# A change to a kernel

A Trainium2 kernel in raw Bass. Each change is traced through the code before it is run; then its result is given, and at the end why.

## The inputs

From the reference program:

~~~python
D_MODEL = 2048
BATCH = 1
SEQ = 256
DEPTH = 2
HEAD_DIM = 128
MIX_WIDTH = 2048
Q_BLOCK = 128
ROPE_THETA = 10000.0
EPS = 1e-6
MASKED = -1e30
FORCED = 1e9
NSA_HEADS = 8
NSA_KV_GROUPS = 2
NSA_CMP_LEN = 32
NSA_CMP_STRIDE = 16
NSA_CMP_HIDDEN = 256
NSA_SEL_LEN = 64
NSA_SEL_TOPN = 16
NSA_WINDOW = 512
DIFF_HEADS = 4
DIFF_QK_DIM = 64
DIFF_V_DIM = 128
DSA_HEADS = 12
DSA_KV_HEADS = 4
IDX_HEADS = 16
IDX_DIM = 64
DSA_TOPK_MAX = 256
MEM_HEADS = 4
MEM_LEN = 256
EVEN_SPLITS = (
    NSA_HEADS * HEAD_DIM,
    6 * NSA_KV_GROUPS * HEAD_DIM,
    NSA_HEADS * 3,
    NSA_HEADS * HEAD_DIM,
    DIFF_HEADS * 2 * DIFF_QK_DIM,
    DIFF_HEADS * 2 * DIFF_QK_DIM,
    DIFF_HEADS * DIFF_V_DIM,
    DIFF_HEADS * DIFF_V_DIM,
    MEM_HEADS * HEAD_DIM,
    MEM_HEADS * HEAD_DIM,
)
EVEN_IN = sum(EVEN_SPLITS)
ODD_IN = sum(ODD_SPLITS)
DEPTH_2 = 1
POOL_WIDTH = 1024
POOL_WINDOWS = (2, 4, 8, 16)
POOL_GROUPS = len(POOL_WINDOWS)
POOL_GROUP = POOL_WIDTH // POOL_GROUPS
def setup_inputs(seed=0):
    out = dict(first_inputs(seed))
    for name, value in second_inputs(seed + 1).items():
        if name != "x":
            out[name + "_2"] = value
    return out
def setup_inputs(seed=0):
    import zlib
    import numpy as np
    out = dict(_drawn_inputs(seed))
    spreads = {}
    factors = {'norm_gain': 3.049,
     'mem_norm_gain': 8.0,
     'mem_qk_gain': 8.0,
     'nsa_qk_gain': 8.0,
     'diff_qk_gain': 5.539,
     'diff_lambda': 7.103,
     'diff_subln_gain': 6.381,
     'dsa_qk_gain': 8.0,
     'g_mix_2': 4.806,
     'g_cross_2': 8.0,
     'g_mem_2': 8.0,
     'g_ffn_2': 64.0,
     'g_final_2': 7.839}
    for name, (base, spread) in spreads.items():
        noise = np.random.default_rng([zlib.crc32(name.encode()), seed]).standard_normal(out[name].shape)
        drawn = base * np.exp(spread * noise) if base else spread * noise
        out[name] = __import__('jax').numpy.asarray(drawn.astype(out[name].dtype))
    for name, factor in factors.items():
        out[name] = (out[name] * factor).astype(out[name].dtype)
    return out
~~~

## The kernel

This version passes the check below. Parts that the changes do not touch are left out, as marked.

~~~python
import math
from contextlib import ExitStack
import concourse.bass as bass
from concourse import mybir
import numpy as np
F32 = mybir.dt.float32
F32R = mybir.dt.float32r
BF16 = mybir.dt.bfloat16
I32 = mybir.dt.int32
U32 = mybir.dt.uint32
ALU = mybir.AluOpType
ACT = mybir.ActivationFunctionType
AX = mybir.AxisListType.X
P = 128
D = 2048
S = 256
# ... lines 17 to 33 left out
def tables():
# ... lines 35 to 46 left out
    out["rope64"] = tiled(rot(t, 32, 10000.0))
# ... lines 48 to 51 left out
    inv2 = (f(500000.0) ** (-np.arange(0, 32, 2, dtype=f) / f(32))).astype(f)
    out["inv2"] = np.tile(inv2[None], (P, 1))
# ... lines 54 to 59 left out
    count = (causal & (dist <= 128)).astype(f) + (causal & (dist % 4 == 0)) + (causal & (dist % 16 == 0))
    out["dil_count"] = tiled(count.astype(f))
    out["dil_mask"] = tiled(np.where(count > 0, 0.0, MASKED).astype(f))
# ... lines 63 to 84 left out
def build_in(nc, A, out, ctx):
# ... lines 86 to 89 left out
    ps = ctx.enter_context(nc.psum_tensor("ps", [P, 8, 512], F32))
# ... lines 91 to 128 left out
    both = sem("both")
# ... lines 130 to 138 left out
    turn_act = sem("turn_act")
    turn_dve = sem("turn_dve")
# ... lines 141 to 154 left out
    late_in = sem("late_in")
# ... lines 156 to 229 left out
    class OutGemm:
        def __init__(self, w, parts, columns):
            self.first, self.parts = len(items) // 4, parts
            self.act0, self.dve0 = evacs[-1]
            self.steps = [[(j, c, j == part[0], j == part[-1]) for c in cols for j in part]
                          for part, cols in zip(parts, columns)]
# ... lines 236 to 243 left out
    MK, MV = [W(8192, 4, S), W(15520, 4, S)], [W(6144, NT, 512), W(16544, NT, 512)]
# ... lines 245 to 264 left out
    g_out = [None, None]
    g_memkv[0] = Gemm(part("mem_w_kv", 0), 0, 1024, ("split2", MKV, MV[0]))
# ... lines 267 to 278 left out
    g_out[0] = OutGemm(part("w_out", 0), ((2, 3), (0, 1)), ((0, 1, 2, 3), (2, 3, 0, 1)))
# ... lines 280 to 283 left out
    g_out[1] = OutGemm(part("w_out", 1), ((3,), (0, 1, 2)), ((0, 1, 2, 3), (3, 0, 1, 2)))
# ... lines 285 to 289 left out
    MIXT, WPOOL, POOLM = W(12288, 8, S), W(14336, 8, S), W(16384, 8, S)
# ... lines 291 to 314 left out
    u_first = [n_static + QTR * order.index(("U", q)) for q in range(PARTS)]
    v_first = [n_static + QTR * order.index(("V", q)) for q in range(PARTS)]
# ... lines 317 to 319 left out
    turn_counts = [(0, 0)]
    class Turn:
        def __init__(self, blocks, split=False, dve_only=False):
            self.first, self.blocks, self.split = len(turn_counts) - 1, blocks, split
            for b, (_, outs) in enumerate(blocks):
                a, d = turn_counts[-1]
                n = len(outs)
                if split:
                    turn_counts.append((a + n, d + n))
                elif (self.first + b) % 2 == 0 and not dve_only:
                    turn_counts.append((a + n, d))
                else:
                    turn_counts.append((a, d + n))
# ... lines 333 to 371 left out
    plan = {}
    plan["mem0"] = row_turn(Y, G_MEM)
    plan["x0"] = row_turn(x, G_X0)
    plan["mk0"] = head_turn(heads_of(MKV, 0, 4), MK[0])
    plan["mk1"] = head_turn(heads_of(MKV1, 0, 4), MK1)
    plan["mq0"] = head_turn(heads_of(M_PROJ, 0, 4), MQT[0])
    def mem_units(l):
        return plain_units(4, lambda h: MQT[l][:, h], lambda h: MK[l][:, h],
                           lambda h: (lambda c_: MV[l][:, c_, h * DH:(h + 1) * DH]),
# ... lines 381 to 429 left out
    plan["y0b"] = row_turn(Y, None, (0, 1))
    plan["x1"] = row_turn(x, G_X1, (2, 3, 0, 1))
# ... lines 432 to 447 left out
    plan["y1b"] = row_turn(Y, None, (0, 1, 2))
    plan["x2"] = row_turn(x, G_MIX, (3, 0, 1, 2))
# ... lines 450 to 466 left out
    plan["x4"] = row_turn(Y, G_FFN)
# ... lines 468 to 518 left out
    mk_kept = nc.dram_tensor("mk_kept", (P, 4, S), F32, kind="Internal").ap()
    mv_kept = nc.dram_tensor("mv_kept", (P, NT, 512), F32, kind="Internal").ap()
# ... lines 521 to 532 left out
    posi = sb("posi", [P, NT], I32)
    inv2 = sb("inv2", [P, 16])
# ... lines 535 to 575 left out
    class Steps:
# ... lines 577 to 607 left out
        def pair(self):
            self.pairs += 1
            self.eng.drain().then_inc(both, 1)
            self.eng.wait_ge(both, 2 * self.pairs)
        def hand(self):
            self.eng.drain().then_inc(handed, 1)
        def take(self):
            self.hands += 1
            self.eng.wait_ge(handed, self.hands)
        def side(self, program, n):
            if program is not None:
                self.slot = n - self.base
                next(program, None)
        def rest(self, program):
            self.slot = 10 ** 6
            for _ in program:
                pass
    @block.tensor
    def _(pe):
        st = Steps(pe, None)
        turns = {}
        def turn_pair(name):
            if name not in turns:
                turns[name] = [turn_steps(plan[name]), 0]
            steps, pair = turns[name]
            if name == "mem0":
                pe.wait_ge(mem_half, 32)
                if pair >= 2:
                    pe.wait_ge(mem_in, 32)
            if name == "x0":
                pe.wait_ge(x_in, 32)
            if name == "mem2":
                pe.wait_ge(mem_in, 64)
            if name == "y0a" and pair == 0:
                pe.wait_ge(o_used, plan["ab"].first + len(plan["ab"].units))
            if name == "y0a" and pair == 0 or name == "y0b" and pair == 0:
                st.take()
            if name in ("x1", "x2"):
                pe.wait_ge(evac_dve, g_out[name == "x2"].dve0 + 4 + pair + 1)
            if name == "x3":
# ... lines 648 to 660 stand in the diff
                        c = 4 * order[j] + k
                        for t in range(NT):
                            o = ps[:, 2 * par + t, 0:width]
# ... lines 664 to 671 stand in the diff
                        turn_pair(turned)
                    if turning and j in turning[1]:
                        turn_pair(turning[0])
                    if side is not None:
                        st.side(side, 4 * (g.first + i) + j)
            def emptied(i):
                if not isinstance(i, int) or g.dve0 + i - 1 > 0:
                    if not g.adds:
                        pe.wait_ge(evac_act, i + (g.act0 - 1))
                    pe.wait_ge(evac_dve, i + (g.dve0 - 1))
            pairs = n_full // 2 if n_full >= 4 and side is None and not turned and not turning else 0
            if pairs:
                first = 0
                if g.dve0 < 3:
                    first = 1
                    for i in range(2):
                        emptied(i)
                        group(i, i, g.step)
                with pe.Fori(first, pairs) as r:
                    for q in range(2):
                        emptied(2 * r + q)
                        group(2 * r + q, q, g.step)
            for i in range(2 * pairs, len(g.widths)):
                emptied(i)
                group(i, i, g.widths[i], turned if i == 0 else None, turning if i == len(g.widths) - 1 else None,
                      g.order if i == 0 else (0, 1, 2, 3))
        def out_part(g, p, rows=None, ahead=0, turning=None, side=None):
            first, sum0, steps = g.part(p)
            for _ in range(ahead):
                turn_pair(rows)
            n_sum = sum0
            for m, (j, c, begins, ends) in enumerate(steps):
                n = first + m
# ... lines 705 to 712 stand in the diff
                for k in range(4):
                    for t in range(NT):
# ... lines 715 to 722 stand in the diff
                if ahead and m == 0 and len(g.parts[p]) > ahead:
                    turn_pair(rows)
                if turning and m in turning[1]:
                    turn_pair(turning[0])
                st.side(side, n)
        def turn(T):
            for _ in turn_steps(T):
                pass
        def turn_steps(T):
            for b, (srcs, outs) in enumerate(T.blocks):
                n = T.first + b
                if n >= 4:
                    a, d = turn_counts[n - 3]
                    if a:
                        pe.wait_ge(turn_act, a)
                    if d:
                        pe.wait_ge(turn_dve, d)
                for i, s in enumerate(srcs):
                    rows, w = s.shape[0], s.shape[-1]
                    mm = pe.transpose(ps[0:w, 4 + n % 4, i * P:i * P + rows], s, ident[0:rows, 0:rows])
                mm.then_inc(turn_ready, 1)
                if b % 2 == 1:
                    yield
        def scores(n):
            u = units[n]
            w = u["nk"] * P
            if n >= u["banks"]:
                pe.wait_ge(p_ready, n - u["banks"] + 1)
            for i in range(2):
                o = ps[:, u["bank"], i * w:(i + 1) * w]
                if u["mask"] is not None:
                    pe.matmul(o, identb[:], u["mask"][:, u["tile"], 0:w], start=(i == 0), stop=False,
                              skip_group_check=True)
                    mm = pe.matmul(o, u["q"][i], u["k"][i][:, 0:w], start=False, stop=True, skip_group_check=True)
                else:
                    mm = pe.matmul(o, u["q"][i], u["k"][i][:, 0:w], start=(i == 0), stop=True,
                                   skip_group_check=True)
            mm.then_inc(s_ready, 1)
        reworked = [0]
        def attend(T):
# ... lines 763 to 804 left out
        def turned(T):
            a, d = turn_counts[T.first + len(T.blocks)]
            pe.wait_ge(turn_act, a)
            pe.wait_ge(turn_dve, d)
# ... lines 809 to 818 left out
        def memory_side(l):
# ... lines 820 to 823 left out
            turned(plan[f"mq{l}"])
# ... lines 825 to 849 left out
        def first_side():
# ... lines 851 to 861 left out
            turned(plan["bk"])
# ... lines 863 to 867 left out
            turned(plan["cht"])
# ... lines 869 to 905 left out
        def pool_side():
# ... lines 907 to 910 left out
            for c in range(8):
                for s in range(NT):
                    pe.matmul(ps[:, 4 + c // 2, (c % 2) * S:(c % 2 + 1) * S], D_PROJ[:, s, c * P:(c + 1) * P],
                              POOLM[:, 4 * s + c // 2], start=(s == 0), stop=(s == NT - 1))
# ... lines 915 to 928 left out
        def index_side():
# ... lines 930 to 936 left out
            turned(plan["ik"])
# ... lines 938 to 950 left out
        gemm(g_memkv[0], turned="mem0")
        gemm(g_memkv[1], turning=("x0", (0, 1, 2)))
        side = keys_side()
        st.begin(g_m[0])
        gemm(g_m[0], side, turned="x0")
        st.rest(side)
        side = first_side()
# ... lines 958 to 962 left out
        gemm(g_gz, side, turning=("y0a", (2, 3)))
        out_part(g_out[0], 0, rows="y0a", side=side)
        st.rest(side)
        turned(plan["ak"])
        pe.wait_ge(evac_dve, g_out[0].dve0 + 4)
        for r, _ in enumerate(attend_steps(plan["as"])):
            compressed(r)
        out_part(g_out[0], 1, rows="y0b", ahead=2, turning=("x1", (3, 5, 6)))
        gemm(g_m[1], turned="x1")
        side = index_side()
# ... lines 973 to 975 left out
        gemm(g_cz, side, turning=("y1a", (3,)))
        out_part(g_out[1], 0, rows="y1a", side=side)
# ... lines 978 to 984 left out
        out_part(g_out[1], 1, rows="y1b", ahead=2, turning=("x2", (5, 9, 10)))
        side = pool_side()
        st.begin(g_in2)
        gemm(g_in2, side, turned="x2")
        st.rest(side)
        st.meet()
        for g in range(4):
            for e in range(2):
                for c in range(2):
                    mm = pe.matmul(ps[:, 4 + g, e * S:(e + 1) * S], WPOOL[:, 2 * g + c, e * P:(e + 1) * P],
                                   MIXT[:, 2 * g + c], start=(c == 0), stop=(c == 1))
            mm.then_inc(mix_ready, 1)
        side = dilated_side()
        st.begin(g_out2)
        out_part(g_out2, 0, side=side)
        st.rest(side)
        st.meet()
        out_part(g_out2, 1, rows="y2", ahead=2, turning=("mem2", (3, 5, 6)))
        gemm(g_xk, turned="mem2")
        gemm(g_xv, turning=("x3", (0, 1, 2)))
        side = cross_side()
        st.begin(g_xq)
        gemm(g_xq, side, turned="x3")
# ... lines 1008 to 1013 left out
        turn(plan["y3"])
        st.meet()
        for j in range(4):
            n = 4 * co_first + j
            pe.wait_ge(lo_done, n + 1)
            for t in range(NT):
                o = ps[:, 2 * (j % 2) + t, :]
                if j >= 2 and t == 0:
                    pe.wait_ge(evac_dve, co_dve0 + j - 1)
                for k in range(4):
                    hi, lo = hT_hi[:, k, t * P:(t + 1) * P], hT_lo[:, k, t * P:(t + 1) * P]
                    wh, wl = w_hi[:, n % RAW, k * 512:(k + 1) * 512], w_lo[:, n % RAW, k * 512:(k + 1) * 512]
                    pe.matmul(o, hi, wh, start=(k == 0), stop=False)
                    pe.matmul(o, hi, wl, start=False, stop=False)
                    mm = pe.matmul(o, lo, wh, start=False, stop=(k == 3))
            mm.then_inc(item_used, 1)
        def scaled_pair(q):
            pe.wait_ge(rows_act, q + 1)
            pe.wait_ge(rows_dve, q + 1)
            turn_pair("x4")
        pe.wait_ge(evac_dve, co_dve0 + 4)
        scaled_pair(0)
        scaled_pair(1)
        def key_scores(g):
            if g == 0:
                turned(plan["sk"])
            pe.wait_ge(evac_act, pq_act0 + g + 1)
            pe.wait_ge(evac_dve, pq_dve0 + g + 1)
            if g >= 2:
                pe.wait_ge(key_act, g - 1)
                pe.wait_ge(key_dve, g - 1)
            for t in range(NT):
                for i in range(4):
                    c = 4 * g + i
                    mm = pe.matmul(ps[:, 4 + (2 * g + t) % 4, i * P:(i + 1) * P], PQT[:, c, t * P:(t + 1) * P],
                                   SKT[:, c % 2], start=True, stop=True)
                mm.then_inc(key_ready, 1)
        for g in range(4):
            if g >= 2:
                pe.wait_ge(evac_act, pq_act0 + g - 1)
                pe.wait_ge(evac_dve, pq_dve0 + g - 1)
# ... lines 1055 to 1063 stand in the diff
                        first = j + k == 0 and c % 2 == 0
                        last = j == 3 and k == 3
                        kc = 4 * j + k
                        pe.matmul(o, w_hi[:, n % RAW, a:a + P], hT_hi[:, kc], start=first, stop=False,
                                  skip_group_check=True)
                        pe.matmul(o, w_hi[:, n % RAW, a:a + P], hT_lo[:, kc], start=False, stop=False,
                                  skip_group_check=True)
                        mm = pe.matmul(o, w_lo[:, n % RAW, a:a + P], hT_hi[:, kc], start=False, stop=last,
                                       skip_group_check=True)
                mm.then_inc(item_used, 1)
                if g == 0 and j < 2:
                    scaled_pair(j + 2)
                if g == 0 and j == 2:
                    turn(plan["sk"])
                if j == 2 and g > 0:
                    key_scores(g - 1)
        key_scores(3)
        st.meet()
        def activations(i, s, q):
            e = u_first[q] - n_static + 4 * i + s
            pe.wait_ge(lo_done, 4 * i + (u_first[q] + s + 1))
            pe.wait_ge(sums_done, 4 * i + (q * QTR + s + 1))
            both_parts = ps[:, s % 2, 0:2 * SD].rearrange("p (n t) -> p n t", n=2)
            for k0 in range(0, KC, 2):
                for k in (k0, k0 + 1):
                    pe.matmul(both_parts, hi_e[:, e % 3, k * P:(k + 1) * P], hT[:, k, :, 0:SD], start=(k == 0),
                              stop=False, skip_group_check=True)
                for k in (k0, k0 + 1):
                    mm = pe.matmul(ps[:, s % 2, 0:SD], lo_e[:, e % 5, k * P:(k + 1) * P], hT_hi[:, k, 0:SD],
                                   start=False, stop=(k == KC - 1), skip_group_check=True)
            mm.then_inc(item_used, 1)
        def dense(i, s):
            n = s + 1
            b = s % 2
            pe.wait_ge(rows_ready, 4 * i + n)
            pe.wait_ge(hot_ready, 4 * i + n)
            pe.wait_ge(kept, 4 * i + n)
            for k in range(TG):
                o = ps[:, 2 + 2 * b + k // 4, (k % 4) * E1:(k % 4 + 1) * E1]
                for n in range(3):
                    mm = pe.matmul(o, hot_r[:, b, k // 2, :, k % 2], hot_g[:, b, k // 2, n, :, k % 2],
# ... lines 1105 to 1171 left out
    def sm(a, n=1):
        return small[:, a:a + n]
# ... lines 1174 to 1192 left out
    ROPE64_IN = W(21632, NT, 128)
    @block.scalar
    def _(act):
        st = Steps(act, act_step)
        late = [0]
        sqs = [0]
        norms = [0]
        def load(dst, src):
            act.dma_start(dst, src).then_inc(late_in, 16)
            late[0] += 16
        def loaded():
            act.wait_ge(late_in, late[0])
# ... lines 1205 to 1210 left out
                return
            act.wait_ge(landed[s], 16 * q + 16)
            act.activation(w_hi[:, s, 0:size], raw[:, s, 0:size], ACT.Copy).then_inc(hi_done, 1)
        deferred = []
        def settle():
            if deferred:
                n = deferred.pop() + 2
                split(n // 4, n % 4, items[n].size if n < n_static else 2048)
        def ahead(n, last=False):
            settle()
            if last:
                deferred.append(n)
                return
            n += 2
            split(n // 4, n % 4, items[n].size if n < n_static else 2048)
        turns = {}
        def turn_pair(name):
            if name not in turns:
                turns[name] = turn_steps(plan[name])
            next(turns[name])
        def gemm(g, side=None, turned=None, turning=None, rows=None):
            def evac(i):
                if g.adds:
                    return
                act.wait_ge(item_used, 4 * (g.first + i) + 4)
                par, w = (g.first + i) % 2, g.widths[i]
                dst = g.dst[1 + i][:, 0, 0:w] if isinstance(g.dst, tuple) else g.dst[:, 0, i * g.step:i * g.step + w]
                act.wait_ge(norm_r, norms[0])
                act.activation(dst, ps[:, 2 * par, 0:w], ACT.Copy, scale=sm(NR)).then_inc(evac_act, 1)
            for i in range(len(g.widths)):
                for j in range(4):
                    ahead(4 * (g.first + i) + j, i == len(g.widths) - 1 and j == 3)
                    if turned and i + j == 0:
                        turn_pair(turned)
                    if rows is not None:
                        norm_part(rows, 4 * i + j, len(g.widths) == 1)
                    if j == 1 and i > 0:
                        evac(i - 1)
                    if i == len(g.widths) - 1 and j == 3:
                        evac(i)
                    if turning and i == len(g.widths) - 1 and j in turning[1]:
                        turn_pair(turning[0])
                    st.side(side, 4 * (g.first + i) + j)
        def out_part(g, p, rows=None, fore=0, turning=None, side=None):
            first, sum0, steps = g.part(p)
            for _ in range(fore):
                turn_pair(rows)
            if rows == "y2":
                for t in range(NT):
                    act.dma_start(Y[:, t], A["mem_2"][t * P:(t + 1) * P]).then_inc(mem_in, 16)
            for m in range(len(steps)):
                ahead(first + m, m == len(steps) - 1)
                if fore and m == 0 and len(g.parts[p]) > fore:
                    turn_pair(rows)
                if turning and m in turning[1]:
                    turn_pair(turning[0])
                st.side(side, first + m)
        def norm_part(rows, slot, short):
            for t in range(NT):
                if slot == (0 if short else 1 + t):
                    act.activation(Y[:, t], rows[:, t], ACT.Square, accum_out=sm(NSUM + t)).then_inc(norm_sum, 1)
                    norms[0] += t
            if slot == (2 if short else 4):
                act.wait_ge(norm_var, norms[0])
                act.activation(sm(NSD, 2), sm(NSUM, 2), ACT.Sqrt).then_inc(norm_sd, 1)
        def turn(T):
            for _ in turn_steps(T):
                pass
        def turn_steps(T):
            for b, (srcs, outs) in enumerate(T.blocks):
                n = T.first + b
                if T.split:
                    act.wait_ge(turn_ready, n + 1)
                    for hi, lo, (c0, c1), gain in outs:
                        act.activation(hi, ps[:, 4 + n % 4, c0:c1], ACT.Copy,
                                       scale=1.0 if gain is None else gain).then_inc(turn_act, 1)
                elif n % 2 == 0:
                    act.wait_ge(turn_ready, n + 1)
                    for dst, (r0, r1), (c0, c1), scale in outs:
                        src = ps[r0:r1, 4 + n % 4, c0:c1]
                        if len(dst.shape) == 3:
                            src = src.rearrange("p (a b) -> p a b", a=dst.shape[1])
                        act.activation(dst, src, ACT.Copy, scale=scale or 1.0).then_inc(turn_act, 1)
                if b % 2 == 1:
                    yield
        def attend(T):
            for _ in attend_steps(T):
                pass
        def attend_steps(T):
            N = len(T.units)
# ... lines 1301 to 1336 left out
        def qk(jobs, tables=(), mid=None, end=None):
# ... lines 1338 to 1341 left out
            for dst, src in tables:
                load(dst, src)
# ... lines 1344 to 1354 left out
        def gain_rows(pairs):
            for slot, ap in pairs:
                load(gsm[:, slot, 0:ap.shape[-1]], ap.partition_broadcast(P))
# ... lines 1358 to 1373 left out
        def memory_side(l):
# ... lines 1375 to 1381 left out
            if l == 0:
                for kept, src in ((mk_kept, MK1), (mv_kept, MV1)):
                    act.dma_start(kept, src).then_inc(kv_out, 16)
                gain_rows([(0, A["diff_qk_gain"][0, 0]), (1, A["diff_qk_gain"][0, 1]), (2, A["nsa_qk_gain"][0, 2])])
                load(LAM.rearrange("p a b -> p (a b)"),
                     A["diff_lambda"][0].rearrange("a b -> (a b)").partition_broadcast(P))
                load(ROPE64, A["rope64"])
                load(ROPE_A, A["rope128"])
                load(PET, A["pe_t"])
                load(W2, A["cmp_w2"])
                load(ROPE_C, A["rope_cmp"])
                load(VIS, A["cmp_vis"])
# ... lines 1394 to 1397 left out
            if l == 0:
                gain_rows([(3, A["nsa_qk_gain"][0, 3])])
# ... lines 1400 to 1407 left out
        def first_side():
# ... lines 1409 to 1431 left out
            gain_rows([(2, A["diff_subln_gain"][0])])
# ... lines 1433 to 1436 left out
            gain_rows([(j, A["nsa_qk_gain"][0, j]) for j in range(2)])
# ... lines 1438 to 1462 left out
            st.pair()
# ... lines 1464 to 1467 left out
            st.pair()
# ... lines 1469 to 1518 left out
        def pool_side():
# ... lines 1520 to 1529 left out
            load(COUNT, A["dil_count"])
            load(W(16896, NT, S), A["dil_mask"])
# ... lines 1532 to 1536 left out
        def index_side():
# ... lines 1538 to 1562 left out
            load(ROPE_IN, A["rope128"])
# ... lines 1564 to 1576 left out
                silu(C_PROJ[:, t, 3664:5200])
                yield
        load(ident[:], A["ident"])
        load(gains[:], A["gains"])
        gain_rows([(3, A["mem_qk_gain"][0, 0]), (1, A["mem_qk_gain"][0, 1]), (2, A["mem_qk_gain"][1, 1])])
        loaded()
        st.meet()
        act.dma_start(W(SCR, NT, S), A["causal"]).then_inc(const_in, 16)
        act.dma_start(W(SCR + 1024, P), A["ident"]).then_inc(const_in, 16)
        act.activation(sm(144), sm(145), ACT.Copy)
        turn_pair("mem0")
        turn_pair("mem0")
        split(0, 0, 2048)
        turn_pair("mem0")
        deferred.append(-1)
        gemm(g_memkv[0], turned="mem0", rows=Y)
        gemm(g_memkv[1], turning=("x0", (0, 1, 2)))
        side = keys_side()
        st.begin(g_m[0])
        gemm(g_m[0], side, turned="x0", rows=x)
        st.rest(side)
        side = first_side()
        st.begin(g_akv)
        gemm(g_akv, side)
        gemm(g_b, side)
        gemm(g_aq, side)
        def hidden(j):
            act.wait_ge(item_used, 4 * cmp_first + 4 * j + 4)
            act.activation(CH[0:32, j], ps[0:32, 2 * ((cmp_first + j) % 2), 0:CMP_HID], ACT.Silu).then_inc(evac_act, 1)
        for m in range(8):
            ahead(4 * cmp_first + m, m == 7)
            if m == 5:
                hidden(0)
            if m == 7:
                hidden(1)
            st.side(side, 4 * cmp_first + m)
        gemm(g_gz, side, turning=("y0a", (2, 3)))
        out_part(g_out[0], 0, rows="y0a", side=side)
        st.rest(side)
        st.pair()
        for r, _ in enumerate(attend_steps(plan["as"])):
            compressed(r)
        st.pair()
        load(MK[1], mk_kept)
        load(MV[1], mv_kept)
        gain_rows([(3, A["mem_qk_gain"][1, 0]), (0, A["dsa_qk_gain"][0, 0]), (1, A["dsa_qk_gain"][0, 1])])
        load(ROPE64_IN, A["rope64"])
        out_part(g_out[0], 1, rows="y0b", fore=2, turning=("x1", (3, 5, 6)))
        gemm(g_m[1], turned="x1", rows=x)
        side = index_side()
        st.begin(g_ci)
        gemm(g_ci, side)
        gemm(g_c, side)
        gemm(g_cz, side, turning=("y1a", (3,)))
        out_part(g_out[1], 0, rows="y1a", side=side)
        st.rest(side)
        st.meet()
        turn(plan["cq"])
        turn(plan["ck"])
        st.meet()
        attend(plan["ac"])
        st.meet()
        load(WPOOL.rearrange("p (g c) e -> p g c e", g=4), A["w_pool_2"][0].rearrange("g (c p) e -> p g c e", p=P))
        load(POOLM, A["pool"].rearrange("p s g t -> p (s g) t"))
        load(sm(176, 8), A["pool_scale_2"])
        act.dma_start(posi[:], A["positions_2"]).then_inc(late_in, 16)
        late[0] += 16
        load(inv2[:], A["inv2"])
        out_part(g_out[1], 1, rows="y1b", fore=2, turning=("x2", (5, 9, 10)))
        side = pool_side()
        st.begin(g_in2)
        gemm(g_in2, side, turned="x2", rows=x)
        st.rest(side)
        st.meet()
        for c in range(8):
            act.wait_ge(mix_ready, c // 2 + 1)
            act.activation(hT_hi[:, c], ps[:, 4 + c // 2, (c % 2) * S:(c % 2 + 1) * S], ACT.Copy,
                           scale=sm(176 + c)).then_inc(mix_hi, 1)
        side = dilated_side()
        st.begin(g_out2)
        out_part(g_out2, 0, side=side)
        st.rest(side)
        st.meet()
        out_part(g_out2, 1, rows="y2", fore=2, turning=("mem2", (3, 5, 6)))
        gemm(g_xk, turned="mem2", rows=Y)
        gemm(g_xv, turning=("x3", (0, 1, 2)))
        side = cross_side()
        st.begin(g_xq)
        gemm(g_xq, side, turned="x3", rows=x)
        st.rest(side)
        st.meet()
        turn(plan["xq"])
        st.meet()
        attend(plan["ax"])
        st.meet()
        turn(plan["y3"])
        st.meet()
        load(IOTA, A["iota"])
        load(GROW, A["ffn_row"].partition_broadcast(P))
        for j in range(2):
            load(SKN[:, j], A["sub_keys"][j])
        def squared(j):
            act.wait_ge(evac_dve, co_dve0 + j + 1)
            for t in range(NT):
                act.activation(Y[:, t, j * 512:(j + 1) * 512], x[:, t, j * 512:(j + 1) * 512], ACT.Square,
                               accum_out=sm(SQUARES + 4 * t + j)).then_inc(quarter_sq, 1)
        for j in range(4):
            ahead(4 * co_first + j, j == 3)
            if j:
                squared(j - 1)
        act.activation(sm(144), sm(145), ACT.Sqrt)
        squared(3)
# ... lines 1689 to 1696 left out
        for q in range(4):
            scale_rows(q)
            if q in (1, 2):
                turn_pair("x4")
        settle()
        turn_pair("x4")
# ... lines 1703 to 1710 left out
        for g in range(4):
            for j in range(4):
                ahead(4 * (pq_first + g) + j, g == 3 and j == 3)
                if g + j == 0:
                    turn_pair("x4")
# ... lines 1716 to 1754 left out
        def u_part(q):
# ... lines 1756 to 1768 left out
            for s in range(RAW):
                if q == 0 and s == RAW - 2:
                    st.pair()
# ... lines 1772 to 1776 left out
                if q == 0 and s == RAW - 2:
                    st.pair()
# ... lines 1779 to 1783 left out
        st.pair()
# ... lines 1785 to 1889 left out
    def _(dve):
# ... lines 1891 to 1921 left out
        def gemm(g, side=None, turned=None, turning=None, normed=False):
# ... lines 1923 to 1933 left out
            for i in range(len(g.widths)):
                for j in range(4):
                    ahead(4 * (g.first + i) + j, i == len(g.widths) - 1 and j == 3)
                    if turned and i + j == 0:
                        turn_pair(turned)
# ... lines 1939 to 1944 left out
                    if turning and i == len(g.widths) - 1 and j in turning[1]:
                        turn_pair(turning[0])
                    st.side(side, 4 * (g.first + i) + j)
        def out_part(g, p, rows=None, fore=0, turning=None, side=None):
            first, sum0, steps = g.part(p)
            n_sum = sum0
            def evac(m):
                dve.wait_ge(item_used, first + m + 1)
                for t in range(NT):
                    xs = x[:, t, steps[m][1] * COLS:(steps[m][1] + 1) * COLS]
                    e = dve.tensor_tensor(xs, xs, ps[:, 2 * ((g.first + n_sum) % 2) + t, :], ALU.add)
                e.then_inc(evac_dve, 1)
            for _ in range(fore):
                turn_pair(rows)
            for m in range(len(steps)):
                if m > 0 and steps[m - 1][3]:
                    evac(m - 1)
                    n_sum += 1
                ahead(first + m, m == len(steps) - 1)
                if m == len(steps) - 1:
                    evac(m)
                if fore and m == 0 and len(g.parts[p]) > fore:
                    turn_pair(rows)
                if turning and m in turning[1]:
                    turn_pair(turning[0])
                st.side(side, first + m)
        def norm_part(slot, short):
            if slot == (1 if short else 3):
                norms[0] += 1
                dve.wait_ge(norm_sum, 2 * norms[0])
                dve.tensor_scalar(sm(NSUM, 2), sm(NSUM, 2), 1.0 / D, EPS, ALU.mult, ALU.add).then_inc(norm_var, 1)
            if slot == (2 if short else 4):
                dve.wait_ge(norm_sd, norms[0])
                dve.reciprocal(sm(NR, 2), sm(NSD, 2)).then_inc(norm_r, 1)
                dve.wait_ge(norm_r, norms[0])
        def turn(T):
            for _ in turn_steps(T):
                pass
        def turn_steps(T):
            for b, (srcs, outs) in enumerate(T.blocks):
# ... lines 1985 to 1991 stand in the diff
                        else:
                            dve.scalar_tensor_tensor(out=lo, in0=src, scalar=gain, in1=hi.bitcast(F32),
                                                     op0=ALU.mult, op1=ALU.subtract).then_inc(turn_dve, 1)
                elif n % 2 == 1:
                    dve.wait_ge(turn_ready, n + 1)
                    for dst, (r0, r1), (c0, c1), scale in outs:
                        src = ps[r0:r1, 4 + n % 4, c0:c1]
                        if len(dst.shape) == 3:
                            src = src.rearrange("p (a b) -> p a b", a=dst.shape[1])
                        if scale:
                            dve.tensor_scalar(dst, src, scale, None, ALU.mult).then_inc(turn_dve, 1)
                        else:
                            dve.tensor_copy(dst, src).then_inc(turn_dve, 1)
                if b % 2 == 1:
                    yield
        def attend(T):
            for _ in attend_steps(T):
                pass
        def attend_steps(T):
            N = len(T.units)
            lag = 2 if T.aside and not T.rework else 3
            for r in range(N + lag):
                if r < N:
                    n = T.first + r
                    w = units[n]["nk"] * P
                    dve.wait_ge(s_ready, n + 1)
                    dve.tensor_reduce(sm(NEG + 2 * (n % 4), 2), hv(ps[:, units[n]["bank"], 0:2 * w], 2), AX, ALU.max,
                                      negate=True).then_inc(m_ready, 1)
                if 1 <= r <= N:
                    n = T.first + r - 1
                    u = units[n]
                    w, c = u["nk"] * P, 2 * (n % 4)
                    dve.wait_ge(p_ready, n + 1)
                    if u["kind"] == "dilated":
                        pb = PB[:, n % 2, :, 0:w]
                        done(dve.tensor_tensor(pb, pb, COUNT[:, u["tile"], 0:w].unsqueeze(1).broadcast_to([P, 2, w]),
                                               ALU.mult))
                        dve.tensor_reduce(sm(RSUM + c, 2), pb, AX, ALU.add).then_inc(a_ready, 1)
                        reworked[0] += 1
                        dve.wait_ge(a_ready, reworked[0])
# ... lines 2032 to 2196 left out
        def first_side():
# ... lines 2198 to 2202 left out
            dve.wait_ge(turn_act, turn_counts[raw_turn.first + len(raw_turn.blocks)][0])
            dve.wait_ge(turn_dve, turn_counts[raw_turn.first + len(raw_turn.blocks)][1])
# ... lines 2205 to 2311 left out
        def rotate_part(c0):
            for t in range(NT):
# ... lines 2314 to 2316 left out
                x1, x2 = v[:, :, 0:16], v[:, :, 16:32]
                r = [hv(W(18624 + 128 * i, 128), 8) for i in range(4)]
                dve.tensor_tensor(r[0], x1, cs, ALU.mult)
                dve.tensor_tensor(r[1], x2, sn, ALU.mult)
                dve.tensor_tensor(r[2], x2, cs, ALU.mult)
                done(dve.tensor_tensor(r[3], x1, sn, ALU.mult))
                dve.tensor_tensor(x1, r[0], r[1], ALU.subtract)
                done(dve.tensor_tensor(x2, r[2], r[3], ALU.add))
        def pool_side():
# ... lines 2326 to 2328 left out
            done(dve.tensor_copy(pf, posi[:]))
            ang, kk, tmp2 = W(18432, NT, 16), W(18464, NT, 16), W(18496, NT, 16)
            for t in range(NT):
                e = dve.tensor_scalar(ang[:, t], inv2[:], sm(184 + t), None, ALU.mult)
# ... lines 2333 to 2336 left out
            parts = []
            for bits in (7, 11):
# ... lines 2339 to 2341 left out
                parts.append(c)
                rest -= c
            parts.append(rest)
            for c in parts:
# ... lines 2346 to 2364 left out
        def index_side():
# ... lines 2366 to 2368 left out
            for t in range(NT):
                for h in range(2):
                    v = hv(C_PROJ[:, t, 2560 + 512 * h:3072 + 512 * h], 8)
                    rotate(v, v, 8, 64, ROPE64_IN[:, t, 0:64], ROPE64_IN[:, t, 64:128])
                    rotate(C_PROJ[:, t, 3584:3648].unsqueeze(1), IK2[:, t, 64 * h:64 * h + 64].unsqueeze(1), 1, 64,
                           ROPE64_IN[:, t, 0:64], ROPE64_IN[:, t, 64:128])
# ... lines 2375 to 2432 left out
        gemm(g_memkv[0], turned="mem0", normed=True)
# ... lines 2434 to 2437 left out
        side = keys_side()
        st.begin(g_m[0])
        gemm(g_m[0], side, turned="x0", normed=True)
        st.rest(side)
        side = first_side()
# ... lines 2443 to 2449 left out
        gemm(g_gz, side, turning=("y0a", (2, 3)))
        out_part(g_out[0], 0, rows="y0a", side=side)
        st.rest(side)
        st.pair()
# ... lines 2454 to 2456 left out
        st.pair()
        st.hand()
        out_part(g_out[0], 1, rows="y0b", fore=2, turning=("x1", (3, 5, 6)))
        gemm(g_m[1], turned="x1", normed=True)
        side = index_side()
# ... lines 2462 to 2464 left out
        gemm(g_cz, side, turning=("y1a", (3,)))
        out_part(g_out[1], 0, rows="y1a", side=side)
# ... lines 2467 to 2474 left out
        out_part(g_out[1], 1, rows="y1b", fore=2, turning=("x2", (5, 9, 10)))
        side = pool_side()
        st.begin(g_in2)
        gemm(g_in2, side, turned="x2", normed=True)
# ... lines 2479 to 2485 left out
        side = dilated_side()
        st.begin(g_out2)
        out_part(g_out2, 0, side=side)
        st.rest(side)
        st.meet()
        out_part(g_out2, 1, rows="y2", fore=2, turning=("mem2", (3, 5, 6)))
        gemm(g_xk, turned="mem2", normed=True)
        gemm(g_xv, turning=("x3", (0, 1, 2)))
        side = cross_side()
        st.begin(g_xq)
        gemm(g_xq, side, turned="x3", normed=True)
# ... lines 2497 to 2521 left out
        for q in range(4):
            scale_rows(q)
            if q in (1, 2):
                turn_pair("x4")
        settle()
        turn_pair("x4")
# ... lines 2528 to 2616 left out
        for g in range(4):
            for j in range(4):
                ahead(4 * (pq_first + g) + j, g == 3 and j == 3)
                if g + j == 0:
                    turn_pair("x4")
# ... lines 2622 to 2654 left out
        st.pair()
        u_split(LOOPS - 1, RAW - 2, 0)
        st.pair()
# ... lines 2658 to 2668 left out
        st.pair()
# ... lines 2670 to 2768 left out
        for q in range(PARTS):
# ... lines 2770 to 2785 left out
            def bank_ends(b):
                if b != END_BANKS[-1]:
                    dve.wait_ge(bank_done, 2 * q + b + 1 if q < LASTU else 2 * LASTU + END_BANKS.index(b) + 1)
# ... lines 2789 to 2827 left out
def kernel(**inputs):
# ... lines 2829 to 2833 left out
    rows = [a.pop("mem_norm_gain")[None], a.pop("norm_gain")] + [
        a.pop(k) for k in ("g_mix_2", "g_mem_2", "g_cross_2", "g_ffn_2")]
    a["gains"] = c(np.concatenate(rows).reshape(7, KC, P).transpose(2, 0, 1))
    a["pool_scale_2"] = c(a["pool_scale_2"].reshape(8, P).T)
    a["positions_2"] = c(a["positions_2"].reshape(NT, P).T)
# ... lines 2839 to 2843 left out
        rows, width = w.shape
# ... lines 2845 to 2877 left out
~~~

## The check

Each version is built for the chip and then run in the instruction-level simulator with its race detector on. The run must end, and the outputs must be finite and agree with the reference within bounds. A version can fail by a data race, a semaphore race, a deadlock, NaN or inf, wrong values, a read of memory that it has not written, or a refusal by the build. The simulator fills memory that was never written with NaN and refuses most reads of bytes that still belong to an earlier tile. The race detector takes semaphore waits and drains, with what follows from them, as order. Queue order serves between TensorE's matmuls and transposes, except in the row-tile case below; on another engine it does not order a compute instruction's write after an earlier compute instruction's read, whatever the distance. It also counts as data races, when nothing orders them, two engines on one PSUM bank and 32-partition quadrant, reads included; two matmuls from different row tiles of one tiling mode into one bank and quadrant; and two Pool instructions in which different Q7 cores both read or both write the same 16 partitions, the cores being counted from each operand's start partition. A wait on an engine's compute instruction covers its earlier compute instructions. Most reads of SBUF or PSUM bytes last written under another tensor's name are refused, padding included.

## Change 1, to the kernel above

~~~diff
--- before.py
+++ after.py
@@ -648,13 +648,13 @@
                 pe.wait_ge(evac_dve, g_out2.dve0 + 8)
             next(steps)
             turns[name][1] += 1
+        def chunk_turned(name, pair, k):
+            return [count + k % 2 + 1 for count in turn_counts[plan[name].first + 2 * pair + k // 2]]
         def gemm(g, side=None, turned=None, turning=None):
             n_full = sum(w == g.step for w in g.widths)
             def group(i, q, width, turned=None, turning=None, order=(0, 1, 2, 3)):
                 par = (g.first + q) % 2
                 for j in range(4):
-                    if turned:
-                        pe.wait_ge(turn_dve, turn_counts[plan[turned].first + 2 * j + 2][1])
                     pe.wait_ge(lo_done, 4 * i + (4 * g.first + j + 1))
                     n = 4 * g.first + j
                     for k in range(4):
@@ -664,8 +664,12 @@
                             hi, lo = hT_hi[:, c, t * P:(t + 1) * P], hT_lo[:, c, t * P:(t + 1) * P]
                             wh = w_hi[:, j, k * width:(k + 1) * width]
                             wl = w_lo[:, j, k * width:(k + 1) * width]
+                            if turned and t == 0:
+                                pe.wait_ge(turn_act, chunk_turned(turned, j, k)[0])
                             pe.matmul(o, hi, wh, start=(j + k == 0), stop=False)
                             pe.matmul(o, hi, wl, start=False, stop=False)
+                            if turned and t == 0:
+                                pe.wait_ge(turn_dve, chunk_turned(turned, j, k)[1])
                             mm = pe.matmul(o, lo, wh, start=False, stop=(j == 3 and k == 3))
                     mm.then_inc(item_used, 1)
                     if turned and j == 0:
@@ -705,8 +709,6 @@
                 if begins:
                     pe.wait_ge(evac_act, g.act0 - (n_sum == 0))
                     pe.wait_ge(evac_dve, g.dve0 + n_sum - 1)
-                if rows:
-                    pe.wait_ge(turn_dve, turn_counts[plan[rows].first + 2 * g.parts[p].index(j) + 2][1])
                 if g is g_out2 and p == 0:
                     pe.wait_ge(mix_lo, 4 * j + 4)
                 pe.wait_ge(lo_done, n + 1)
@@ -715,8 +717,12 @@
                         o = ps[:, 2 * ((g.first + n_sum) % 2) + t, :]
                         hi, lo = hT_hi[:, 4 * j + k, t * P:(t + 1) * P], hT_lo[:, 4 * j + k, t * P:(t + 1) * P]
                         wh, wl = w_hi[:, n % RAW, k * COLS:(k + 1) * COLS], w_lo[:, n % RAW, k * COLS:(k + 1) * COLS]
+                        if rows and t == 0:
+                            pe.wait_ge(turn_act, chunk_turned(rows, g.parts[p].index(j), k)[0])
                         pe.matmul(o, hi, wh, start=begins and k == 0, stop=False)
                         pe.matmul(o, hi, wl, start=False, stop=False)
+                        if rows and t == 0:
+                            pe.wait_ge(turn_dve, chunk_turned(rows, g.parts[p].index(j), k)[1])
                         mm = pe.matmul(o, lo, wh, start=False, stop=ends and k == 3)
                 mm.then_inc(item_used, 1)
                 n_sum += ends
@@ -1055,9 +1061,9 @@
             for j in range(4):
                 n = 4 * (pq_first + g) + j
                 pe.wait_ge(lo_done, n + 1)
-                if g == 0:
-                    pe.wait_ge(turn_dve, turn_counts[plan["x4"].first + 2 * j + 2][1])
                 for k in range(4):
+                    if g == 0:
+                        pe.wait_ge(turn_dve, chunk_turned("x4", j, k)[1])
                     for c in range(4):
                         o = ps[:, 2 * (g % 2) + c // 2, (c % 2) * S:(c % 2 + 1) * S]
                         a = k * 512 + c * P
@@ -1985,7 +1991,7 @@
                 n = T.first + b
                 if T.split:
                     for m, (hi, lo, (c0, c1), gain) in enumerate(outs):
-                        dve.wait_ge(turn_act, turn_counts[n + 1][0])
+                        dve.wait_ge(turn_act, turn_counts[n][0] + m + 1)
                         src = ps[:, 4 + n % 4, c0:c1]
                         if gain is None:
                             dve.tensor_tensor(lo, src, hi.bitcast(F32), ALU.subtract).then_inc(turn_dve, 1)
~~~

### Trace

1. The hunks in order.
   - Hunk 1a adds `chunk_turned(name, pair, k)`, which turns a (turn, pair, chunk) triple into two counts from `turn_counts`, one for `turn_act` and one for `turn_dve`.
   - Hunk 1b removes, in PE `gemm`/`group`, the per-`j` wait on `turn_dve`.
   - Hunk 2 adds, per `k` at `t == 0`, a `turn_act` wait before the `hi` matmuls and a `turn_dve` wait before the `lo` matmul. It touches `hT_hi`, `hT_lo` and banks `2 * par + t`.
   - Hunk 3 removes the per-step `turn_dve` wait in PE `out_part`; hunk 4 adds the same per-chunk waits there.
   - Hunk 5 moves the `x4` `turn_dve` wait inside the `k` loop.
   - Hunk 6 changes the DVE wait in split `turn_steps` from `turn_counts[n + 1][0]` to `turn_counts[n][0] + m + 1`. It touches PSUM bank `4 + n % 4`, the `hi` and `lo` tiles and `turn_act`.

2. The arithmetic of `chunk_turned`. For a split turn, `turn_counts.append((a + n, d + n))` adds `len(outs)` to both counts per block. One `turn_pair` call runs two blocks, since the generator yields at `b % 2 == 1`. The old wait for pair `j` used entry `first + 2*j + 2`. Four chunks of 128 columns are consumed per pair (`c = 4 * order[j] + k`), so there are two chunks per block. `D` = 2048 gives 16 chunks, which is 4 pairs or 8 blocks. `row_turn` itself is left out. The sizes still fit: a block transposes sources into `i * P` columns of one 512-column fp32 bank, and two chunks times two token tiles make four sources. `outs` therefore holds two entries, each 256 columns wide.
   Take base (0, 0), pair 0. k=0 gives 1, k=1 gives 2, k=2 gives entry 1 = 2, plus 1 = 3, and k=3 gives 4. Pair 3 with k=3 gives entry 7 = 14, plus 2 = 16. The old waits were 4 and 16 at the ends of those pairs. The last chunk's count equals the old one, so the helper is consistent.

3. PE `gemm`. Is each `hi` chunk ready at its read? ACT issues `act.activation(hi, ...).then_inc(turn_act, 1)` once per chunk, and the PE waits for exactly that chunk's count. At `t == 1` the wait made at `t == 0` has already passed for the same `c`, and a chunk covers both token tiles. The `lo` matmul at `t == 0` waits on `turn_dve`, and `t == 1` follows it on the same engine. Groups with `i > 0` come after all 16 chunks. With `order` not the identity, the pair index is still `j`, as in the removed line. This closes.

4. Could the PE waits deadlock? At j=0 the PE waits for counts up to 4 above the base, which belong to pair 0. For `mem0` and `x0`, `turn_pair(turned)` after j=0 issues the last pair, and three pairs were issued before it (`turning=("x0", (0, 1, 2))`). For j=3, the k=3 count is 16, and pair 3 was transposed after j=0. ACT and DVE also call `turn_pair(turned)` at `i + j == 0`. No wait names a count above the old maximum for its pair. This closes.

5. PE `out_part`. `g.parts[p].index(j)` gives the pair. For `y0a`, parts (2, 3) give pairs 0 and 1. For `y1b`, parts (0, 1, 2) give pairs 0, 1 and 2, with `ahead=2` and the third pair turned after m=0. At m=0 only pair 0 is needed. A revisit of the same `j` for another column waits on a value already passed. This closes.

6. The `x4` loop. Only `turn_dve` is waited on here. Is `hi` covered? DVE increments for chunk `m` only after waiting for `turn_act` at `turn_counts[n][0] + m + 1`, which is that chunk's ACT write. Its `lo` increment therefore implies `hi`. At j=0, k=0 the wait needs the first chunk only. The `hi` read closes through this chain.

7. The DVE wait, as a data dependence. The lines are `dve.wait_ge(turn_act, turn_counts[n][0] + m + 1)`, then a read of `ps[:, 4 + n % 4, c0:c1]` and of `hi`. For m=0 the chunk's `hi` has landed. For m=1 the count equals the old value. The bytes read from `hi` are therefore ordered.

8. The same wait, as bank access. Question: who else touches bank `4 + n % 4` while DVE runs m=0? Take the first block of `mem0`, calling its base `turn_act` count A. The PE transposes and raises `turn_ready`. ACT waits `turn_ready >= n + 1` once, then issues two activations without any further wait. The first reads columns 0:256 and raises `turn_act` to A+1. The second reads columns 256:512 of the same bank on all 128 partitions and raises it to A+2.
   Before the change DVE waited for `turn_counts[n + 1][0]` = A+2 at both values of m, so both ACT reads were complete before its first PSUM read. Now m=0 passes at A+1. DVE then reads `ps[:, 4 + n % 4, 0:256]` while ACT's second activation may be reading columns 256:512.

9. Is there any other order between those two accesses? ACT has no wait on `turn_dve` or any DVE semaphore between its two activations. DVE has no wait between the m=0 test and its PSUM read other than A+1. A+1 covers ACT's first instruction and earlier ones, not the second. Disjoint columns do not help: the Trainium skill (PSUM) states that two engines on one bank and 32-partition quadrant collide, ScalarE-read with VectorE-read included, even at disjoint columns. The check counts reads of the same bank too. The suspicion stands, and it repeats for every split block, such as n+1 and the blocks of `x0` and `x4`.

10. PE reuse of the turn banks. For n >= 4 the PE waits `turn_counts[n - 3]` on both semaphores, which is the end of block n-4, the last turn block in that bank. That stays ordered. The PE matmuls in `gemm` and `out_part` use banks 0 to 3, away from 4 to 7, so starting them earlier adds no bank conflict with the turn.

11. Semaphore and build matters. `turn_act` is still raised only by ACT and `turn_dve` only by DVE, so the intermediate thresholds are each met by one engine's ordered increments. No operand shape, dtype or allocation changes.

12. Weighing. The PE-side chunk waits hold. The DVE wait was what kept DVE out of the bank until ACT had finished both chunks, and lowering it to one chunk leaves ACT's second read and DVE's first read of one bank unordered from the first split turn, `mem0`. The values would probably be right in simulation, but the race detector should report a PSUM bank conflict between ACT and DVE. Nothing else found comes earlier.

Verdict before the run: it fails with a data race (chance of passing: 4 in 100).

### Result

The version failed with a data race.

~~~text
PsumBankConflict: PSUM bank conflict (core 0): DVE READ(ps) and the earlier Activation READ(ps) both use PSUM bank 4, partitions 0-31, and nothing orders them: the earlier instruction is Activation instruction #10 and engine DVE is only synchronized with Activation instructions through #9.
Prior Instruction I-17922 : ACT Activation out=[dt.float32r@hT_set+512:[[8192, 128], [1, 256]]] in=[dt.float32@ps_set+2304:[[4096, 128], [1, 256]], 0, dt.float32@gains_set+1:[[112, 128], [1, 1]], 0] func=ActivationFunctionType.Copy  update:S[turn_act]++1
Current Instruction I-21610 : DVE TensorScalarPtr wait:S[turn_act]>=1 out=[dt.float32r@hT_set+256:[[8192, 128], [1, 256]]] in=[dt.float32@ps_set+2048:[[4096, 128], [1, 256]], dt.float32@gains_set:[[112, 128], [1, 1]], dt.float32@hT_set:[[8192, 128], [1, 256]]] op0=AluOpType.mult reverse0=False op1=AluOpType.subtract reverse1=False apply_transpose=False is_tensor_scalar_addr=False is_scalar_tensor_tensor=True is_tensor_tensor_scan=False negate_second_output=False  update:S[turn_dve]++1
~~~

## Trying a fix

Step 8 found this fault. DVE I-21610 passes `turn_act` >= 1 and reads bank 4 from ps_set+2048, while Activation #10 (I-17922) reads it from ps_set+2304; DVE knows Activation only through #9. `turn_counts[n][0] + m + 1` is at fault; both ACT reads must finish first.

~~~diff
--- before.py
+++ after.py
@@ -1992,5 +1992,5 @@
                 if T.split:
                     for m, (hi, lo, (c0, c1), gain) in enumerate(outs):
-                        dve.wait_ge(turn_act, turn_counts[n][0] + m + 1)
+                        dve.wait_ge(turn_act, turn_counts[n + 1][0])
                         src = ps[:, 4 + n % 4, c0:c1]
                         if gain is None:
~~~

In every split block DVE now waits for both activations, so its bank reads follow theirs. The finer PE waits stay: each `hi` matmul needs its own ACT write, each `lo` matmul its own DVE write, and the `x4` count implies both. The counts are reachable and end at the old totals. What remains is a dependence in left-out code on the removed whole-pair waits, which looks unlikely. Chance of passing: 93 in 100.

The patched version passed the check.

The run confirms that restoring `turn_counts[n + 1][0]` cures the fault, with the PE chunk waits kept; it was not run on a chip. Given up is DVE starting on a block's first chunk while ACT still reads the second. Those PE waits passed together, none tested alone. The forecast's remark on whole-pair waits was a guess at left-out lines.

## Why change 1 failed

Two engines may not use one PSUM bank and quadrant at once, reads and disjoint columns included; the check's text and the Trainium skill's PSUM page both say so. Before the change, `turn_counts[n + 1][0]` did two jobs: it made `hi` ready, and it kept DVE out of the bank until both ACT reads had finished. The lowered count still did the first job only.

A chip would be harmed if the two overlap: the skill page measured such a pair of reads as raising `PSUM_COLLISION`, mostly with wrong data.

The trace in hindsight. The forecast was right, and by the real cause. Steps 8 and 9 decided it, and both hold. Step 2 inferred two outs of 256 columns per block while `row_turn` is left out; the message bears out that width and both offsets for this block. Step 4 also leaned on left-out PE lines for the earlier `mem0` pairs. The patched version leaves the PE chunk waits of steps 3 to 6 as the change made them, and its run passed with them in place.

To carry over. When a wait on another engine's PSUM reads is lowered from a whole block to one chunk, check that engine's remaining accesses to the same bank and quadrant, not just whether the needed chunk has been written.
